# A change to a kernel

A Trainium2 kernel in raw Bass. Each change is traced through the code before it is run; then its result is given, and at the end why.

## The inputs

From the reference program:

~~~python
D_MODEL = 1024
BATCH = 1
SEQ = 256
DEPTH = 2
MIX_WIDTH = D_MODEL
N_MIX_GROUPS = 4
GROUP_WIDTH = MIX_WIDTH // N_MIX_GROUPS
HEAD_DIM = 64
N_HEADS_G = GROUP_WIDTH // HEAD_DIM
NORM_EPS = 1e-6
NEG_INF = -1e30
ROPE_THETA = 500000.0
ROPE_DIMS = HEAD_DIM // 4
RET_THETA = 10000.0
RET_CHUNK = 128
MOBA_BLOCK = 256
MOBA_TOPK = 3
SSM_D_INNER = GROUP_WIDTH
SSM_HEADDIM = 64
SSM_HEADS = SSM_D_INNER // SSM_HEADDIM
SSM_NGROUPS = 2
SSM_D_STATE = 128
SSM_CONV = 4
SSM_CHUNK = 256
SSM_CONV_CH = SSM_D_INNER + 2 * SSM_NGROUPS * SSM_D_STATE
NSA_CMP_BLOCK = 32
NSA_CMP_STRIDE = 16
NSA_CMP_HIDDEN = 256
NSA_SLC_BLOCK = 64
NSA_SLC_TOPK = 16
NSA_WINDOW = 512
NSA_FORCE_BONUS = 1e6
PEER_HEADS = 8
PEER_NKEYS = 128
PEER_EXPERTS = PEER_NKEYS * PEER_NKEYS
PEER_KEY_DIM = 128
PEER_TOPK = 16
PEER_TOKEN_BLOCK = 128
Q_BLOCK = 128
SEQ_MULTIPLE = 256
IN_COLS = sum(w for _, w in IN_SPLITS)
kernel_name = 'hybrid_ret_moba_ssd_nsa_peer'
_drawn_inputs = setup_inputs
def setup_inputs(seed: int = 0) -> dict:
    key = jax.random.key(seed)
    k = jax.random.split(key, 23)
    f32 = jnp.float32
    L = DEPTH
    def normal(kk, shape, scale):
        return scale * jax.random.normal(kk, shape, f32)
    def gain(kk, shape):
        return 1.0 + 0.05 * jax.random.normal(kk, shape, f32)
    flat_cmp = NSA_CMP_BLOCK * HEAD_DIM
    dt0 = jnp.exp(jax.random.uniform(k[7], (L, SSM_HEADS), f32, math.log(1e-3), math.log(1e-1)))
    return {
        'x': normal(k[0], (BATCH, SEQ, D_MODEL), 1.0),
        'norm_mix': gain(k[1], (L, D_MODEL)),
        'w_in': normal(k[2], (L, D_MODEL, IN_COLS), D_MODEL ** -0.5),
        'ret_norm': gain(k[3], (L, GROUP_WIDTH)),
        'ssm_conv_w': normal(k[4], (L, SSM_CONV, SSM_CONV_CH), SSM_CONV ** -0.5),
        'ssm_conv_b': normal(k[5], (L, SSM_CONV_CH), 0.02),
        'ssm_dt_bias': dt0 + jnp.log(-jnp.expm1(-dt0)),
        'ssm_a_log': jnp.log(jax.random.uniform(k[8], (L, SSM_HEADS), f32, 1.0, 16.0)),
        'ssm_d': gain(k[9], (L, SSM_HEADS)),
        'ssm_norm': gain(k[10], (L, SSM_D_INNER)),
        'nsa_pe_k': normal(k[11], (L, NSA_CMP_BLOCK, HEAD_DIM), 0.1),
        'nsa_w1_k': normal(k[12], (L, flat_cmp, NSA_CMP_HIDDEN), flat_cmp ** -0.5),
        'nsa_w2_k': normal(k[13], (L, NSA_CMP_HIDDEN, HEAD_DIM), NSA_CMP_HIDDEN ** -0.5),
        'nsa_pe_v': normal(k[14], (L, NSA_CMP_BLOCK, HEAD_DIM), 0.1),
        'nsa_w1_v': normal(k[15], (L, flat_cmp, NSA_CMP_HIDDEN), flat_cmp ** -0.5),
        'nsa_w2_v': normal(k[16], (L, NSA_CMP_HIDDEN, HEAD_DIM), NSA_CMP_HIDDEN ** -0.5),
        'w_out': normal(k[17], (L, MIX_WIDTH, D_MODEL), MIX_WIDTH ** -0.5),
        'norm_ffn': gain(k[18], (L, D_MODEL)),
        'peer_wq': normal(k[19], (L, D_MODEL, PEER_HEADS * 2 * PEER_KEY_DIM), D_MODEL ** -0.5),
        'peer_keys': normal(k[20], (L, PEER_HEADS, 2, PEER_NKEYS, PEER_KEY_DIM), PEER_KEY_DIM ** -0.5),
        'peer_u': normal(k[21], (L, PEER_EXPERTS, D_MODEL), D_MODEL ** -0.5),
        'peer_v': normal(k[22], (L, PEER_EXPERTS, D_MODEL), PEER_HEADS ** -0.5),
        'norm_final': gain(k[6], (D_MODEL,)),
    }
def setup_inputs(seed=0):
    import zlib
    import numpy as np
    out = dict(_drawn_inputs(seed))
    spreads = {}
    factors = {'nsa_pe_k': 4.192}
    for name, (base, spread) in spreads.items():
        noise = np.random.default_rng([zlib.crc32(name.encode()), seed]).standard_normal(out[name].shape)
        drawn = base * np.exp(spread * noise) if base else spread * noise
        out[name] = jnp.asarray(drawn.astype(out[name].dtype))
    for name, factor in factors.items():
        out[name] = (out[name] * factor).astype(out[name].dtype)
    return out
~~~

## The kernel

This version passes the check below. Parts that the changes do not touch are left out, as marked.

~~~python
from contextlib import ExitStack
import numpy as np
import concourse.bass as bass
from concourse import mybir
F32 = mybir.dt.float32
F32R = mybir.dt.float32r
F16 = mybir.dt.float16
U32 = mybir.dt.uint32
ALU = mybir.AluOpType
ACT = mybir.ActivationFunctionType
AX = mybir.AxisListType
P = 128
DEPTH, SEQ, D = 2, 256, 1024
TT = SEQ // P
DC = D // P
HD, NH = 64, 4
GW = HD * NH
# ... lines 18 to 23 left out
CHUNKS = CMP_LEN * HD // P
# ... lines 25 to 60 left out
GATE, DT, K_WIN, V_WIN, K_CMP, V_CMP, K_SLC, V_SLC = 0, 12, 128, 192, 256, 320, 384, 448
NSA_Q, MOBA_Q, MOBA_K, MOBA_V, RET_Q, RET_K, RET_V, RET_G, SSM_Z = (256 * i for i in range(2, 11))
YW = 11 * 256
CONSTS = {}
_at = 0
for _name, _width in (("ident", 128), ("tri", 384), ("negk", 384), ("negq", 384), ("gamma", 16),
# ... lines 67 to 79 left out
def shape_constants():
# ... lines 81 to 86 left out
    put("ident", np.eye(P))
# ... lines 88 to 94 left out
    put("gamma", np.concatenate([np.exp(rise), np.exp(-rise) * HD ** -0.5], 2))
# ... lines 96 to 99 left out
        both = [np.concatenate([co, co], 1), np.concatenate([-si, si], 1)]
        return [b.reshape(TT, P, n).transpose(1, 0, 2) for b in both]
    cr, sr = rope(HD, 10000.0)
# ... lines 103 to 125 left out
class Signals:
    def __init__(self, sem):
# ... lines 128 to 148 left out
        self.roped = sem("roped")
        self.da_ready = sem("da_ready")
        self.tr_done = sem("tr_done")
        self.tr_evac = sem("tr_evac")
# ... lines 153 to 176 left out
        self.o_ready = sem("o_ready")
        self.w_done = sem("w_done")
        self.w_used = sem("w_used")
        self.w_mul = sem("w_mul")
        self.pair_done = sem("pair_done")
        self.vlo_ready = sem("vlo_ready")
def program(nc, x_t, stream, params, consts, w_last, out_t):
    ctx = ExitStack()
    with ctx:
        def sb(name, shape, dt=F32):
            return ctx.enter_context(nc.sbuf_tensor(name, shape, dt))
        x_in = [ctx.enter_context(nc.semaphore(f"x_in{k}")) for k in range(4)]
        cn_in = ctx.enter_context(nc.semaphore("cn_in"))
        stored = ctx.enter_context(nc.semaphore("stored"))
        wf_in = ctx.enter_context(nc.semaphore("wf_in"))
        f_var = ctx.enter_context(nc.semaphore("f_var"))
        f_rs = ctx.enter_context(nc.semaphore("f_rs"))
        f_step = ctx.enter_context(nc.semaphore("f_step"))
        f_out = ctx.enter_context(nc.semaphore("f_out"))
        s_ones = ctx.enter_context(nc.semaphore("s_ones"))
        id_in = ctx.enter_context(nc.semaphore("id_in"))
        p_sq = ctx.enter_context(nc.semaphore("p_sq"))
        dt_abs = ctx.enter_context(nc.semaphore("dt_abs"))
        dt_one = ctx.enter_context(nc.semaphore("dt_one"))
        dt_ln = ctx.enter_context(nc.semaphore("dt_ln"))
        hid_tr = ctx.enter_context(nc.semaphore("hid_tr"))
# ... lines 203 to 209 stand in the diff
        vb_ready = ctx.enter_context(nc.semaphore("vb_ready"))
        acs_done = ctx.enter_context(nc.semaphore("acs_done"))
        cs_ready = ctx.enter_context(nc.semaphore("cs_ready"))
        cs_exp = ctx.enter_context(nc.semaphore("cs_exp"))
        xc_ready = ctx.enter_context(nc.semaphore("xc_ready"))
        seg_exp = ctx.enter_context(nc.semaphore("seg_exp"))
        rt_sub = ctx.enter_context(nc.semaphore("rt_sub"))
        rt_exp = ctx.enter_context(nc.semaphore("rt_exp"))
        rt_tr = ctx.enter_context(nc.semaphore("rt_tr"))
        g_rs = ctx.enter_context(nc.semaphore("g_rs"))
        cs_done = ctx.enter_context(nc.semaphore("cs_done"))
        dve_step = ctx.enter_context(nc.semaphore("dve_step"))
        def signals_of(layer):
            return Signals(lambda name: ctx.enter_context(nc.semaphore(f"{name}_{layer}")))
        signals = [signals_of(layer) for layer in range(DEPTH)]
        X = sb("X", [P, TT, D])
        WF = sb("WF", [P, D])
        ring = sb("ring", [P, SLOTS, PIECE])
        HX = sb("HX", [P, 2, DC, SEQ], F32R)
        HH, HL = HX[:, 0, :, :], HX[:, 1, :, :]
        WH = sb("WH", [P, 2, PIECE], F32R)
        WL = sb("WL", [P, 2, PIECE], F32R)
        G = sb("G", [P, KEYS, SEQ])
        CN = sb("CN", [P, NCONST])
        PR = sb("PR", [P, NPARAM])
        ones = sb("ones", [P, P])
        DG = sb("DG", [P, TT, P])
        NS = sb("NS", [P, 16])
        ssum = NS[:, 0:4].rearrange("p (t h) -> p t h", t=TT)
        mean, root, rs, nt = (NS[:, i:i + TT] for i in (4, 6, 8, 10))
# ... lines 240 to 243 left out
        STG = sb("STG", [P, 2, 2, SEQ])
        SQ = sb("SQ", [P, TT, D])
        PS = ctx.enter_context(nc.psum_tensor("PS", [P, 8, 512], F32))
        def cn(name, lo=0, hi=None):
            a, b = CONSTS[name]
            return CN[:, a + lo:(b if hi is None else a + hi)]
        def pr(name, lo=0, hi=None):
            a, b = PARAMS[name]
            return PR[:, a + lo:(b if hi is None else a + hi)]
        ident = cn("ident")
        Gf = G[:, :, :].rearrange("p e t -> p (e t)")
        used = [0]
        def region(width):
            lo = used[0]
            used[0] += width
            assert used[0] <= KEYS * SEQ
            return Gf[:, lo:lo + width]
        Y = region(TT * YW).rearrange("p (t n) -> p t n", t=TT)
        XC = region(6 * SEQ).rearrange("p (b n) -> p b n", b=6)
        XS = region(TT * GW).rearrange("p (t n) -> p t n", t=TT)
        XDT = region(TT * GW).rearrange("p (t n) -> p t n", t=TT)
        T = region(12 * SEQ).rearrange("p (b n) -> p b n", b=12)
        TQ_NSA, TQ_MOBA, TK_MOBA, TQ_RET, TK_RET, TK_WIN, TK_SLC = 0, 2, 4, 6, 8, 10, 11
        SC4 = [region(NH * 384).rearrange("p (h n) -> p h n", h=NH) for _ in range(2)]
        PT = [region(NH * 384).rearrange("p (h n) -> p h n", h=NH) for _ in range(2)]
        SEG = region(NH * 384).rearrange("p (h n) -> p h n", h=NH)
        GS = region(2 * 384).rearrange("p (g n) -> p g n", g=2)
# ... lines 271 to 277 stand in the diff
        BL = region(2 * CHUNKS * 32).rearrange("p (s j c) -> p s j c", s=2, j=CHUNKS)
        HV = region(2 * 2 * P).rearrange("p (s b h c) -> p s b h c", s=2, b=2, h=NH)
        HID = region(2 * 2 * P).rearrange("p (s n) -> p s n", s=2)
        KC = region(CPAD)
        VB = region(GW).rearrange("p (h n) -> p h n", h=NH)
        CS = region(TT * NH * CPAD).rearrange("p (t h c) -> p t h c", t=TT, h=NH)
        CP = region(TT * P).rearrange("p (t n) -> p t n", t=TT)
        SM = region(256)
        _s = [0]
        def small(n):
            lo = _s[0]
            _s[0] += n
            assert _s[0] <= 256
            return SM[:, lo:lo + n]
        mx = small(8)
        negm = [small(8) for _ in range(3)]
        rsum = [small(8) for _ in range(3)]
        rinv = [small(8) for _ in range(3)]
        cmx, csum, cinv = small(8), small(8), small(8)
        gate = small(24)
# ... lines 298 to 305 stand in the diff
        QT = late(0, 4096).rearrange("p (b n) -> p b n", b=16)
        S = late(4096, 4096).rearrange("p (t b n) -> p t b n", t=TT, b=16)
        CAND = [late(8192 + 2048 * t, 2048).rearrange("p (h n) -> p h n", h=HEADS) for t in range(TT)]
        EQ = late(0, 2048).rearrange("p (h k a) -> p h k a", h=HEADS, k=TOPK)
        EQ2 = late(2048, 2048).rearrange("p (h k a) -> p h k a", h=HEADS, k=TOPK)
        V16 = late(14336, 512).rearrange("p (t b k) -> p t b k", t=TT, b=16)
        I16 = late(14848, 512).rearrange("p (t b k) -> p t b k", t=TT, b=16).bitcast(U32)
        VC = late(15360, 256).rearrange("p (t h k) -> p t h k", t=TT, h=HEADS)
        PC = late(15616, 256).rearrange("p (t h k) -> p t h k", t=TT, h=HEADS).bitcast(U32)
        late_s = late(15872, 512)
        PAB = late_s[:, 0:128].bitcast(U32).rearrange("p (h k) -> p h k", h=HEADS)
        esum = late_s[:, 128:144]
        RT = late(12544, 768).rearrange("p (t k n) -> p t k n", t=TT, k=3)
        iota_ps = PS[:, 3, 0:TOPK]
        v_ps = PS[:, 3, 16:16 + P].rearrange("p (h k) -> p h k", h=HEADS)
        i_ps = PS[:, 3, 256:256 + 2 * P].rearrange("p (h e k) -> p e h k", h=HEADS, e=2)
        O2 = OH[:, :, 0:OW]
        O1 = OH[:, :, OW:OW + 2 * P]
        iota3 = IOB[:, 0:3 * IW].rearrange("p (a b) -> p a b", a=3)
        iota1 = IOB[:, 3 * IW:3 * IW + P]
        w_whole = PS[:, 2:4, 3 * P:4 * P]
        w_part = [PS[:, 2:4, a * P:(a + 1) * P] for a in range(2)]
        GH, GL = HH, HL
        bank = [PS[:, b, :] for b in range(8)]
        def h_part(k, c):
            return bank[H_BANK[k][c // 2]][:, c % 2 * SEQ:(c % 2 + 1) * SEQ]
        with nc.Block() as block:
            @block.sync
            def _(sp):
# ... lines 335 to 337 left out
                sp.dma_start(cn("ident"), consts[:, 0:P]).then_inc(id_in, 16)
# ... lines 339 to 374 left out
            def _(pool):
                for layer in range(DEPTH):
# ... lines 377 to 384 left out
                    for q, n in enumerate(pieces):
# ... lines 386 to 416 left out
            def _(pe):
                for layer in range(DEPTH):
# ... lines 419 to 423 left out
                    def spin(o, n):
                        for _ in range(n):
# ... lines 426 to 437 left out
                    def by_column(u, b, first=0):
                        for k in range(2):
# ... lines 440 to 443 left out
                            for i, c in enumerate(range(DC)):
# ... lines 445 to 485 left out
                    sets = [0]
                    def turn(blocks):
                        k = sets[0]
                        if k >= 2:
                            pe.wait_ge(L.tr_evac, k - 1)
                        for i, b in enumerate(blocks):
                            mm = nc.tensor.transpose(bank[2 + k % 2][:, i * P:(i + 1) * P], b, ident)
                        mm.then_inc(L.tr_done, 1)
                        sets[0] += 1
                    def columns(c):
                        return [Y[:, t, c + i * P:c + (i + 1) * P] for i in range(2) for t in range(TT)]
# ... lines 497 to 502 left out
                        if a_first:
                            nc.tensor.matmul(o[:, 0:128], a[:, 0:P], b[:, 0:P], start=True, stop=True)
                            mm = nc.tensor.matmul(o[:, 128:384], a[:, P:SEQ], b[:, 0:SEQ], start=True, stop=True)
                        else:
                            nc.tensor.matmul(o[:, 0:256], a[:, 0:P], b[:, 0:SEQ], start=True, stop=True)
                            mm = nc.tensor.matmul(o[:, 256:384], a[:, P:SEQ], b[:, P:SEQ], start=True, stop=True)
                        mm.then_inc(L.sc_done, 1)
                        scored[0] += 1
                    def half(block, h):
                        return T[(h % 2) * HD:(h % 2) * HD + HD, block, :]
                    def values(weights, v, b=6):
                        for h in range(NH):
                            w, vh = weights(h), v(h)
                            nc.tensor.matmul(bank[b][:, h * HD:(h + 1) * HD], w[:, 0:P], vh[0], start=True, stop=True)
                            o = bank[b][:, 256 + h * HD:256 + (h + 1) * HD]
                            nc.tensor.matmul(o, w[:, P:2 * P], vh[0], start=True, stop=False)
                            mm = nc.tensor.matmul(o, w[:, 2 * P:3 * P], vh[1], start=False, stop=True)
                        mm.then_inc(L.pv_done, 1)
                    def y_values(c, step):
                        return lambda h: [Y[:, t, c + h * step:c + h * step + HD] for t in range(TT)]
                    def turn_group(buf, g):
                        for h in range(NH):
                            pe.wait_ge(L.exp_done, 8 * g + 2 * h + 2)
                            turn([buf[:, h, i * P:(i + 1) * P] for i in range(3)])
                    if layer == 0:
                        pe.wait_ge(s_ones, 1)
                        spin(h_part(0, 0)[:, 0:P], 13)
# ... lines 530 to 538 stand in the diff
                    pe.wait_ge(L.roped, 2)
                    turn(columns(NSA_Q))
                    for g in range(2):
                        scores(XC[:, 2 + g, :], XC[:, 4 + g, :], False)
                    def compress(m):
                        i, k = m // 4, m % 4
                        if k == 0:
                            pe.wait_ge(padded, 2 * layer + 1)
                            pe.wait_ge(L.blocks_ready, i + 1)
                        w = piece(slot_of_w1(m)).rearrange("p (j m) -> p j m", j=CHUNKS // 4)
                        for j in range(CHUNKS // 4):
                            mm = nc.tensor.matmul(bank[7][32 * j:32 * j + 32, i * 256:(i + 1) * 256],
                                                  BL[:, i, CHUNKS // 4 * k + j, :], w[:, j, :],
                                                  start=(k == 0), stop=(k == 3), tile_position=(0, 32 * j))
                        mm.then_inc(L.piece_done, 1)
                    def two_scores(key, h):
                        for i in (h, h + 1):
                            scores(half(TQ_NSA + i // 2, i), half(key, i), True)
                    dta_t = dta.rearrange("p (t h) -> p t h", t=TT)
                    tri = cn("tri")
                    def acr(pair):
                        for i in range(2):
                            h = 2 * pair + i
                            nc.tensor.matmul(bank[6][:, i * SEQ:(i + 1) * SEQ], DA[:, 0, h, :], tri[:, 0:SEQ],
                                             start=True, stop=False)
                            mm = nc.tensor.matmul(bank[6][:, i * SEQ + P:(i + 1) * SEQ], DA[:, 1, h, :],
                                                  tri[:, SEQ:SEQ + P], start=False, stop=True)
                        mm.then_inc(L.acr_done, 1)
                    project(11, (0,))
                    pe.wait_ge(L.tr_evac, 4)
# ... lines 569 to 598 left out
                    values(lambda h: SEG[:, h, :], lambda h: [XDT[:, t, h * HD:(h + 1) * HD] for t in range(TT)])
                    project(14, (1,))
                    compress(7)
                    pe.wait_ge(L.tr_evac, 8)
# ... lines 603 to 609 left out
                    pe.wait_ge(L.roped, 3)
                    turn(columns(MOBA_Q))
                    turn(columns(MOBA_K))
# ... lines 613 to 617 left out
                    for b in range(2):
                        mm = nc.tensor.matmul(bank[7][:, 96:160], HV[:, 1, b, :, :].rearrange("p h c -> p (h c)"),
                                              pr("w2v", b * HD, (b + 1) * HD), start=(b == 0), stop=(b == 1))
                    mm.then_inc(kcvc_done, 1)
                    pe.wait_ge(L.tr_evac, 14)
# ... lines 623 to 631 left out
                    for h in range(NH):
                        for t in range(TT):
                            at_ = 256 + (2 * t + h // 2) * CPAD
                            mm = nc.tensor.matmul(bank[7 - h % 2][:, at_:at_ + CPAD],
                                                  half(TQ_NSA + h // 2, h)[:, t * P:(t + 1) * P],
                                                  KC[(h % 2) * HD:(h % 2) * HD + HD, :], start=True, stop=True)
# ... lines 638 to 640 left out
                    pe.wait_ge(L.roped, 4)
                    turn(columns(RET_Q))
                    turn(columns(RET_K))
                    project(17, (0,))
                    pe.wait_ge(cs_exp, layer + 1)
                    turn([CS[:, t, :, :].rearrange("p h c -> p (h c)") for t in range(TT)])
                    pe.wait_ge(L.tr_evac, 16)
# ... lines 648 to 650 left out
                    pe.wait_ge(L.tr_evac, 17)
# ... lines 652 to 658 left out
                    values(lambda h: SC4[1][:, h, :], y_values(RET_V, HD), 7)
                    pe.wait_ge(L.tr_evac, 21)
                    pe.wait_ge(L.pv_evac, 4)
                    values(lambda h: PT[0][:, h, :], y_values(MOBA_V, HD))
                    def m_turn(k, ready, n):
# ... lines 664 to 667 left out
                        for i in range(2):
                            for t in range(TT):
                                at = (2 * i + t) * P
                                mm = nc.tensor.transpose(bank[2 + k % 2][:, at:at + P],
                                                         M[:, t, (c + i) * P:(c + i + 1) * P], ident)
# ... lines 673 to 797 left out
                    for k in range(3):
                        for t in range(TT):
                            o = bank[k][:, t * P:(t + 1) * P] if k < 2 else w_whole[:, t, :]
                            mm = nc.tensor.transpose(o, RT[:, t, k, :], ident)
# ... lines 802 to 857 left out
            def _(act):
# ... lines 859 to 865 left out
                for layer in range(DEPTH):
# ... lines 867 to 883 left out
                    def take(n, next_too=True):
# ... lines 885 to 893 left out
                        dst = Y[:, :, c:c + 256]
# ... lines 895 to 903 left out
                    def taken(dst, width=512):
                        k = turned[0]
                        act.wait_ge(L.tr_done, k + 1)
# ... lines 907 to 910 left out
                    def exps(g, buf, heads=range(NH)):
                        act.wait_ge(L.negm_ready, g + 1)
                        for h in heads:
                            for t in range(TT):
                                s = buf[:, h, 0:P] if t == 0 else buf[:, h, P:3 * P]
                                k = t * NH + h
                                nc.scalar.activation(s, s, ACT.Exp, bias=negm[g][:, k:k + 1], scale=HD ** -0.5,
                                                     accum_out=rsum[g][:, k:k + 1]).then_inc(L.exp_done, 1)
                    def probabilities(buf):
                        for h in range(NH):
                            taken(buf[:, h, :], 384).then_inc(L.tr_evac, 1)
# ... lines 922 to 928 left out
                    rough_root(mean, root, L.var_ready, L.rs_ready, 1)
# ... lines 930 to 942 left out
                    act.wait_ge(L.tr_done, 1)
                    for s in range(2):
                        nc.scalar.copy(K2[0:HD, s, :], bank[2][0:HD, s * SEQ:(s + 1) * SEQ])
                        cp = nc.scalar.copy(K2[HD:P, s, 0:SEQ - 1], bank[2][HD:P, s * SEQ + 1:(s + 1) * SEQ])
                    cp.then_inc(L.tr_evac, 1)
                    turned[0] += 1
                    taken(T[:, TK_WIN:TK_WIN + 2, :]).then_inc(L.tr_evac, 1)
# ... lines 950 to 956 left out
                    nc.scalar.activation(gate.rearrange("p (t k) -> p t k", t=TT), Y[:, :, GATE:GATE + 12],
# ... lines 958 to 960 left out
                    taken(XS[:, :, :]).then_inc(L.tr_evac, 1)
                    taken(T[:, TQ_NSA:TQ_NSA + 2, :]).then_inc(L.tr_evac, 1)
# ... lines 963 to 989 left out
                    taken(T[:, TQ_MOBA:TQ_MOBA + 2, :]).then_inc(L.tr_evac, 1)
                    taken(T[:, TK_MOBA:TK_MOBA + 2, :]).then_inc(L.tr_evac, 1)
# ... lines 992 to 995 left out
                    taken(T[:, TQ_RET:TQ_RET + 2, :]).then_inc(L.tr_evac, 1)
                    taken(T[:, TK_RET:TK_RET + 2, :]).then_inc(L.tr_evac, 1)
                    act.wait_ge(cs_ready, layer + 1)
                    nc.scalar.activation(CS[:, :, :, :], CS[:, :, :, :], ACT.Exp, scale=HD ** -0.5).then_inc(cs_exp, 1)
                    upper(2 * PROJ.index(17) + 1)
                    taken(CP[:, :, :], 256).then_inc(L.tr_evac, 1)
# ... lines 1002 to 1017 left out
                    rough_root(rvar, rroot, L.g_var, g_rs, 1)
                    rough_root(gvar, groot[:, 0:4], L.g_var, g_rs, 2)
# ... lines 1020 to 1031 left out
                    rough_root(mean, root, L.var_ready, L.rs_ready, 2)
# ... lines 1033 to 1156 left out
                        high_g((s + 1) % SLOTS, s + 1)
                    def rounds_out(lo, hi):
                        with act.Fori(lo, hi) as r:
                            for s in range(SLOTS):
                                high_v(r, s)
                                high_g((s + 1) % SLOTS, r * SLOTS + (s + 1))
                    rounds_out(1, HK // SLOTS - 1)
                    act.wait_ge(L.pair_done, HK // 2)
                    rounds_out(HK // SLOTS - 1, TILES // SLOTS - 1)
                    for s in range(SLOTS):
                        high_v0(TILES - SLOTS + s)
                        if s < SLOTS - 1:
                            high_g(s + 1, TILES - SLOTS + s + 1)
                    nc.scalar.activation(NS[:, 12:13], ident[:, 0:1], ACT.Sqrt)
                    for k in range(4):
                        squares(k // 2, k % 2, 4 + k + 1)
                act.wait_ge(f_var, 1)
                nc.scalar.activation(root, mean, ACT.Sqrt).then_inc(f_rs, 1)
            @block.vector
            def _(dve):
                nc.vector.memset(ones[:, :], 1.0).then_inc(s_ones, 1)
                n = [0]
                for layer in range(DEPTH):
                    L = signals[layer]
                    last = signals[layer - 1]
                    def step(ins):
                        n[0] += 1
# ... lines 1184 to 1189 stand in the diff
                        return V.scalar_tensor_tensor(out=r, in0=t, scalar=1.5, in1=r, op0=ALU.add, op1=ALU.mult)
                    def add_x(t, h, b):
                        V.tensor_tensor(X[:, t, h * 512:h * 512 + 512], X[:, t, h * 512:h * 512 + 512], bank[b],
                                        ALU.add).then_inc(L.x_added, 1)
                    def norm(k, weight):
                        if k == 1:
                            dve.wait_ge(L.sq_ready, 4)
                        elif layer > 0:
                            dve.wait_ge(last.sq_ready, 8)
                        else:
                            dve.wait_ge(p_sq, 4)
                            dve.wait_ge(id_in, 16)
                        V.scalar_tensor_tensor(out=mean, in0=ssum[:, :, 0], scalar=EPS, in1=ssum[:, :, 1], op0=ALU.add,
                                               op1=ALU.add).then_inc(L.var_ready, 1)
                        dve.wait_ge(L.var_ready, k + 1)
                        dve.wait_ge(L.rs_ready, k + 1)
                        step(V.reciprocal(rs, root))
                        step(newton(mean, rs, nt))
                        for t in range(TT):
                            V.tensor_scalar(DG[:, t, :], ident, rs[:, t:t + 1], None, ALU.mult).then_inc(L.diag_ready, 1)
                        if k == 0:
                            dve.wait_ge(L.s_par, 16)
                        for c in range(DC):
                            if c % 2 == 0:
                                dve.wait_ge(L.hh_ready, (DC + N_OUT) * k + c + 2)
                            V.scalar_tensor_tensor(out=HL[:, c, :], in0=h_part(k, c), scalar=pr(weight, c, c + 1),
                                                   in1=HH[:, c, :].bitcast(F32), op0=ALU.mult,
# ... lines 1217 to 1231 left out
                    def rope(y, cos, sin, half, heads):
# ... lines 1233 to 1240 left out
                        return V.tensor_tensor(y, a, b, ALU.add)
                    def gated(k, col):
                        dve.wait_ge(L.z_exp, k + 2)
                        V.scalar_tensor_tensor(out=TB[:, 512 * k:512 * k + 512].rearrange("p (t n) -> p t n", t=TT),
                                               in0=bank[(len(PROJ) - 2 + k) % 2].rearrange("p (t n) -> p t n", t=TT),
                                               scalar=1.0, in1=Y[:, :, col:col + GW], op0=ALU.add,
                                               op1=ALU.mult).then_inc(silu_done, 1)
                    def masked(buf, first, hs):
                        for h in hs:
                            dve.wait_ge(L.sc_done, first + h + 1)
                            V.tensor_tensor(buf[:, h, :], bank[4 + h % 2][:, 0:384], cn("negq"), ALU.add).then_inc(L.sc_evac, 1)
                    def maxima(g, buf, first):
# ... lines 1253 to 1255 left out
                        V.tensor_scalar(negm[g], mx, -(HD ** -0.5), None, ALU.mult).then_inc(L.negm_ready, 1)
                    def heads(flat):
                        return flat.rearrange("p (t h d) -> p t h d", t=TT, h=NH)
                    def columns(f8):
                        return bc(f8.rearrange("p (t h) -> p t h", t=TT), 3, HD)
                    def m_part(c):
                        return M[:, :, c:c + GW].rearrange("p t (h d) -> p t h d", h=NH)
                    def nsa_factor(g, kind):
                        dve.wait_ge(L.exp_done, 8 * g + 8)
                        step(V.reciprocal(rinv[g], rsum[g]))
# ... lines 1266 to 1270 left out
                    norm(0, "norm_mix")
                    if layer == 0:
                        dve.wait_ge(cn_in, 16)
                        nc.vector.tensor_copy(iota3[:, :, 0:IC], cn("iota").rearrange("p (a b) -> p a b", a=3))
                        step(nc.vector.tensor_copy(iota1, cn("iota", 0, P)))
                    conv = pr("conv_w", 0, 30)
                    step(V.tensor_scalar(conv, conv, 0.5, None, ALU.mult))
                    w = pr("conv_w").rearrange("p (b j) -> p b j", b=6)
                    for u in range(N_XBC):
                        dve.wait_ge(L.piece_done, 2 * u + 2)
                        src = bank[u % 2].rearrange("p (k n) -> p k n", k=2)
                        for k in range(2):
                            b = 2 * u + k
                            ins = V.tensor_scalar(XC[:, b, :], src[:, k, :], w[:, b, CONV - 1:CONV],
                                                  pr("conv_b", b, b + 1), ALU.mult, ALU.add)
                        step(ins)
                        for late in range(1, CONV):
                            for k in range(2):
                                b = 2 * u + k
                                ins = V.scalar_tensor_tensor(out=XC[:, b, late:SEQ], in0=src[:, k, 0:SEQ - late],
                                                             scalar=w[:, b, CONV - 1 - late:CONV - late],
                                                             in1=XC[:, b, late:SEQ], op0=ALU.mult, op1=ALU.add)
                            if late < CONV - 1:
                                step(ins)
                            else:
                                ins.then_inc(L.conv_ready, 1)
# ... lines 1297 to 1306 stand in the diff
                    V.tensor_tensor(dte, dtx, dtz, ALU.min).then_inc(dt_abs, 1)
                    dve.wait_ge(L.tr_evac, 1)
                    for s, pe_name in enumerate(("pe_k", "pe_v")):
                        k2 = K2[:, s, :].rearrange("p (c j e) -> p e j c", e=2, j=CMP_STRIDE // 2)
                        for hi in range(2):
                            src = k2[:, 0, :, hi:hi + NCMP]
                            ins = V.tensor_tensor(BL[:, s, 8 * hi:8 * hi + 8, 0:NCMP], src,
                                                  bc(pr(pe_name, 8 * hi, 8 * hi + 8), 2, NCMP), ALU.add)
                            if hi == 1:
                                ins.then_inc(L.blocks_ready, 1)
                    for u in range(N_XBC):
                        dve.wait_ge(conv_tanh, N_XBC * layer + u + 1)
                        ins = V.scalar_tensor_tensor(out=XC[:, 2 * u:2 * u + 2, :],
                                                     in0=bank[4 + u].rearrange("p (k n) -> p k n", k=2), scalar=1.0,
                                                     in1=XC[:, 2 * u:2 * u + 2, :], op0=ALU.add, op1=ALU.mult)
                    ins.then_inc(xc_ready, 1)
                    dve.wait_ge(L.evac, 3)
                    rope(Y[:, :, NSA_Q:NSA_Q + GW].rearrange("p t (b n) -> p t b n", n=HD)[:, :, :, 0:ROPE16],
                         cn("c16"), cn("s16"), ROPE16 // 2, NH).then_inc(L.roped, 1)
                    dve.wait_ge(dt_exp, 2 * layer + 1)
                    V.tensor_scalar(dtu, dte, 1.0, None, ALU.add).then_inc(dt_one, 1)
                    dve.wait_ge(dt_one, layer + 1)
                    step(V.tensor_scalar(dtd, dtu, -1.0, None, ALU.add))
                    step(V.tensor_scalar(dtz, dtd, 0.0, None, ALU.is_equal))
                    step(V.tensor_tensor(dtd, dtd, dtz, ALU.add))
                    step(V.reciprocal(dtd, dtd))
# ... lines 1333 to 1336 left out
                    step(V.tensor_tensor(dtl, dtl, dtz, ALU.add))
# ... lines 1338 to 1340 left out
                    step(V.tensor_tensor(dtx, dtx, dtl, ALU.add))
# ... lines 1342 to 1346 left out
                    def decays(pair):
                        dve.wait_ge(L.acr_done, pair + 1)
                        for i in range(2):
                            h = 2 * pair + i
                            V.scalar_tensor_tensor(out=SEG[:, h, 0:256], in0=bank[6][:, i * SEQ:(i + 1) * SEQ],
                                                   scalar=acs[:, h:h + 1], in1=cn("negk", 0, 256),
                                                   op0=ALU.subtract, op1=ALU.add)
                            V.scalar_tensor_tensor(out=SEG[:, h, 256:384], in0=bank[6][:, i * SEQ + P:(i + 1) * SEQ],
                                                   scalar=acs[:, 4 + h:5 + h], in1=cn("negk", 256, 384),
                                                   op0=ALU.subtract, op1=ALU.add).then_inc(L.seg_ready, 1)
                    def rope_ret(k):
                        y = Y[:, :, RET_Q + k * GW:RET_Q + k * GW + GW].rearrange("p t (b n) -> p t b n", n=HD)
                        step(rope(y, cn("cr"), cn("sr"), HD // 2, NH))
                        g = cn("gamma").rearrange("p (t b) -> p t b", t=TT)[:, :, k * NH:k * NH + NH]
                        return V.tensor_tensor(y, y, bc(g, 3, HD), ALU.mult)
# ... lines 1362 to 1369 left out
                    step(V.tensor_scalar(gate, gate, 1.0, None, ALU.add))
                    step(V.reciprocal(gate, gate))
# ... lines 1372 to 1377 left out
                    dve.wait_ge(L.tr_evac, 3)
# ... lines 1379 to 1381 left out
                    rope(Y[:, :, MOBA_Q:MOBA_Q + 2 * GW].rearrange("p t (b n) -> p t b n", n=HD)[:, :, :, 0:ROPE16],
                         cn("c16"), cn("s16"), ROPE16 // 2, 2 * NH).then_inc(L.roped, 1)
# ... lines 1384 to 1387 left out
                    step(V.tensor_tensor(heads(yb), heads(XS[:, :, :].rearrange("p t n -> p (t n)")),
                                         bc(bc(pr("ssm_d"), 2, HD), 1, TT), ALU.mult))
                    dve.wait_ge(L.roped, 3)
# ... lines 1391 to 1393 left out
                    V.tensor_tensor(ya, bank[6].rearrange("p (t n) -> p t n", t=TT), yb.rearrange("p (t n) -> p t n", t=TT),
                                    ALU.add).then_inc(L.pv_evac, 1)
                    dve.wait_ge(L.evac, 8)
                    rope_ret(1).then_inc(L.roped, 1)
# ... lines 1398 to 1402 left out
                    V.tensor_tensor(VB[:, :, :], bc(bank[7][:, 96:160], 1, NH), bc(cn("blkd"), 2, HD),
# ... lines 1404 to 1407 left out
                    dve.wait_ge(L.roped, 4)
# ... lines 1409 to 1411 left out
                    step(V.tensor_tensor(m_part(768), m_part(768), heads(TA[:, 0:512]), ALU.add))
                    cs_e = CS[:, :, :, :].rearrange("p t (i e) c -> p e t i c", e=2)
                    dve.wait_ge(cs_done, 2 * layer + 2)
                    for e in range(2):
                        V.tensor_tensor(cs_e[:, e], bank[7 - e][:, 256:384].rearrange("p (t i c) -> p t i c", t=TT, i=2),
                                        bc(cn("cmpneg").rearrange("p (t c) -> p t c", t=TT), 2, 2), ALU.add).then_inc(L.b6_free, 1)
# ... lines 1418 to 1423 left out
                    step(V.tensor_reduce(csum, cs8, AX.X, ALU.add))
                    step(V.reciprocal(cinv, csum))
# ... lines 1426 to 1428 left out
                    for h in range(NH):
                        dve.wait_ge(L.sc_done, 15 + h)
                        V.tensor_tensor(SC4[1][:, h, :], bank[4 + h % 2][:, 0:384], cn("tri"),
                                        ALU.mult).then_inc(L.sc_evac, 1)
                    dve.wait_ge(L.pv_done, 4)
                    V.tensor_tensor(heads(TA[:, 0:512]), heads(bank[6]), columns(cinv), ALU.mult).then_inc(L.pv_evac, 1)
                    dve.wait_ge(L.pv_evac, 4)
                    V.tensor_tensor(m_part(768), m_part(768), heads(TA[:, 0:512]), ALU.add).then_inc(L.m_ready, 1)
                    gated(1, SSM_Z)
                    dve.wait_ge(L.pv_evac, 4)
                    dve.wait_ge(silu_done, 2 * layer + 2)
                    ra, rb = TB[:, 1024:1536], TB[:, 1536:2048]
                    dve.wait_ge(L.pv_done, 5)
                    V.tensor_copy(ra, bank[7]).then_inc(L.pv_evac, 1)
                    dve.wait_ge(L.pv_evac, 5)
                    step(V.tensor_tensor(rb, ra, ra, ALU.mult))
                    step(V.tensor_reduce(rvar, rb.rearrange("p (k n) -> p k n", n=HD), AX.X, ALU.add))
                    V.tensor_scalar(rvar, rvar, 1.0 / HD, EPS, ALU.mult, ALU.add).then_inc(L.g_var, 1)
                    step(V.tensor_tensor(ya, ya, TB[:, 512:1024].rearrange("p (t n) -> p t n", t=TT), ALU.mult))
                    lower_m(0)
                    step(V.tensor_tensor(yb.rearrange("p (t n) -> p t n", t=TT), ya, ya, ALU.mult))
                    step(V.tensor_reduce(gvar, yb.rearrange("p (k n) -> p k n", n=P), AX.X, ALU.add))
                    V.tensor_scalar(gvar, gvar, 1.0 / P, EPS, ALU.mult, ALU.add).then_inc(L.g_var, 1)
                    nsa_factor(2, None)
                    dve.wait_ge(L.pv_done, 6)
                    V.tensor_tensor(m_part(256), heads(bank[6]), columns(rinv[2]), ALU.mult).then_inc(L.pv_evac, 1)
                    step(V.tensor_tensor(ra, ra, TB[:, 0:512], ALU.mult))
# ... lines 1456 to 1467 stand in the diff
                    lower_m(2)
                    lower_m(3)
                    dve.wait_ge(L.piece_done, 2 * WQ0 - 1)
                    add_x(0, 0, OUT_BANK[0])
                    add_x(1, 0, OUT_BANK[2])
                    dve.wait_ge(L.half_done, 1)
                    add_x(0, 1, OUT_BANK[1])
                    dve.wait_ge(L.piece_done, 2 * WQ0)
                    add_x(1, 1, OUT_BANK[3])
                    norm(1, "norm_ffn")
                    def halves(dst, b):
                        return V.tensor_reduce(dst, bank[b].rearrange("p (a n) -> p n a", a=2), AX.X, ALU.add)
                    for k in range(2 * N_WQ):
                        dve.wait_ge(L.piece_done, 2 * WQ0 + k + 1)
                        halves(QT[:, k, :], QT_BANK[k % 4]).then_inc(L.qt_evac, 1)
                    def fold(k):
                        dve.wait_ge(L.piece_done, U0 + k + 1)
                        halves(G[:, k, :], WIDE_BANK[k % 4]).then_inc(L.folded, 1)
                    def top16(rows, vals, idxs):
                        for r, v in zip(rows, vals):
                            ins = V.max(v[:, 0:8], r)
                        step(ins)
                        for r, v, i in zip(rows, vals, idxs):
                            V.max_index(i[:, 0:8], v[:, 0:8], r)
                            ins = V.match_replace(r, v[:, 0:8], r, -3e38)
                        step(ins)
# ... lines 1494 to 1506 left out
                    for t in range(TT):
# ... lines 1508 to 1511 left out
                        step(V.tensor_tensor(CAND[t].rearrange("p h (a b) -> p h a b", a=TOPK),
                                             bc(v[:, 0], 3, TOPK), bc(v_ps, 2, TOPK), ALU.add))
# ... lines 1514 to 1518 left out
                        for e in range(2):
# ... lines 1520 to 1527 left out
                            V.tensor_reduce(RT[:, t, e, :].rearrange("p (h k) -> p h k", h=HEADS), EQ2, AX.X,
                                            ALU.add).then_inc(L.rt_ready, 1)
                            dve.wait_ge(L.rt_ready, 2 * t + e + 1)
                    dve.wait_ge(rt_exp, layer + 1)
                    for t in range(TT):
                        step(V.tensor_reduce(esum[:, 0:8], VC[:, t, :, :], AX.X, ALU.add))
                        step(V.reciprocal(esum[:, 8:16], esum[:, 0:8]))
# ... lines 1535 to 1547 left out
                    def one_hot(g):
                        for i in range(4):
# ... lines 1550 to 1552 left out
                            parts = PS[:, 2 + t // P, 0:2 * P].rearrange("p (a n) -> p a n", a=2)[:, :, t % P]
# ... lines 1554 to 1609 left out
                nc.vector.scalar_tensor_tensor(out=mean, in0=ssum[:, :, 0], scalar=EPS, in1=ssum[:, :, 1], op0=ALU.add,
                                               op1=ALU.add).then_inc(f_var, 1)
                dve.wait_ge(f_var, 1)
                dve.wait_ge(f_rs, 1)
                nc.vector.reciprocal(rs, root).then_inc(f_step, 1)
# ... lines 1615 to 1620 left out
                nc.vector.scalar_tensor_tensor(out=rs, in0=nt, scalar=1.5, in1=rs, op0=ALU.add,
# ... lines 1622 to 1628 left out
    L, k, n = w.shape
    return w.reshape(L, DC, P, n // P, P).transpose(0, 3, 2, 1, 4).reshape(L, n // P, P, PIECE)
def by_token(w):
    L = w.shape[0]
    return w.reshape(L, 2, DC // 2, P, 256).transpose(0, 1, 3, 2, 4).reshape(L, 2, P, PIECE)
def lay_out(inp):
    f = {k: np.asarray(v) for k, v in inp.items()}
    L = DEPTH
    w_in = f["w_in"]
    off, at = {}, 0
    for name, width in (("ret_q", GW), ("ret_k", GW), ("ret_v", GW), ("ret_g", GW), ("moba_q", GW), ("moba_k", GW),
                        ("moba_v", GW), ("z", GW), ("xbc", 768), ("dt", 4), ("nsa_q", GW), ("k_cmp", HD),
                        ("v_cmp", HD), ("k_slc", HD), ("v_slc", HD), ("k_win", HD), ("v_win", HD), ("gate", 12)):
# ... lines 1642 to 1645 left out
    for name, c in (("gate", GATE), ("dt", DT), ("k_win", K_WIN), ("v_win", V_WIN)):
# ... lines 1647 to 1653 left out
    for i, name in enumerate(("nsa_w1_k", "nsa_w1_v")):
# ... lines 1655 to 1657 left out
    for k, (c, _) in enumerate(M_PAIRS):
# ... lines 1659 to 1680 left out
    w2k = f["nsa_w2_k"].reshape(L, 2, P, 1, HD)
    put("w2k", np.broadcast_to(w2k, (L, 2, P, 2, HD)).transpose(0, 2, 1, 3, 4))
    put("w2v", f["nsa_w2_v"].reshape(L, 2, P, HD).transpose(0, 2, 1, 3))
# ... lines 1684 to 1700 left out
~~~

## The check

Each version is built for the chip and then run in the instruction-level simulator with its race detector on. The run must end, and the outputs must be finite and agree with the reference within bounds. A version can fail by a data race, a semaphore race, a deadlock, NaN or inf, wrong values, a read of memory that it has not written, or a refusal by the build. The simulator fills memory that was never written with NaN and refuses most reads of bytes that still belong to an earlier tile.

## Change 1, to the kernel above

~~~diff
--- before.py
+++ after.py
@@ -203,7 +203,6 @@
         padded = ctx.enter_context(nc.semaphore("padded"))
         silu_done = ctx.enter_context(nc.semaphore("silu_done"))
         conv_tanh = ctx.enter_context(nc.semaphore("conv_tanh"))
-        dup_ready = ctx.enter_context(nc.semaphore("dup_ready"))
         dt_exp = ctx.enter_context(nc.semaphore("dt_exp"))
         kcvc_done = ctx.enter_context(nc.semaphore("kcvc_done"))
         kc_ready = ctx.enter_context(nc.semaphore("kc_ready"))
@@ -271,7 +270,6 @@
         DA = region(TT * NH * P).rearrange("p (t h n) -> p t h n", t=TT, h=NH)
         Mf = region(TT * D)
         M = Mf.rearrange("p (t n) -> p t n", t=TT)
-        DUP = region(TT * 6 * P).rearrange("p (t b e n) -> p t b e n", t=TT, b=6, e=2)
         TA = region(1024)
         TB = region(2048)
         K2 = region(2 * SEQ).rearrange("p (s n) -> p s n", s=2)
@@ -298,8 +296,9 @@
         dtx, dte, dtu, dtl, dtd, dtz, dta = (small(8) for _ in range(7))
         avec = small(4)
         acs = small(8)
-        gvar, grs = small(4), small(4)
-        rvar, rrs, gnt, rroot, groot = (small(8) for _ in range(5))
+        grs = small(4)
+        rrs, rroot, groot = (small(8) for _ in range(3))
+        rvar, rnt, gvar, gnt = PS[:, 7, 0:8], PS[:, 7, 8:16], PS[:, 7, 16:20], PS[:, 7, 20:24]
         rbase = 64 * SEQ
         def late(lo, width):
             return Gf[:, rbase + lo:rbase + lo + width]
@@ -530,9 +529,20 @@
                     h_turn(0)
                     for n in (0, 1, 2, 3, 4, 5):
                         project(n)
-                    pe.wait_ge(dup_ready, 2 * layer + 2)
-                    turn([DUP[:, t, b, :, :].rearrange("p e n -> p (e n)") for b in (2, 3) for t in range(TT)])
-                    turn([DUP[:, t, b, :, :].rearrange("p e n -> p (e n)") for b in (0, 4) for t in range(TT)])
+                    def turn_twice(cs):
+                        k = sets[0]
+                        if k >= 2:
+                            pe.wait_ge(L.tr_evac, k - 1)
+                        for i, (c, t) in enumerate([(c, t) for c in cs for t in range(TT)]):
+                            for e in range(2):
+                                mm = nc.tensor.matmul(bank[2 + k % 2][HD * e:HD * e + HD, i * P:(i + 1) * P],
+                                                      Y[:, t, c:c + HD], ident, start=True, stop=True,
+                                                      tile_position=(0, HD * e))
+                        mm.then_inc(L.tr_done, 1)
+                        sets[0] += 1
+                    pe.wait_ge(L.roped, 1)
+                    turn_twice((K_CMP, V_CMP))
+                    turn_twice((K_WIN, K_SLC))
                     project(6)
                     pe.wait_ge(xc_ready, layer + 1)
                     turn([XC[:, b, t * P:(t + 1) * P] for t in range(TT) for b in range(2)])
@@ -1184,6 +1194,10 @@
                         ins.then_inc(dve_step, 1)
                         dve.wait_ge(dve_step, n[0])
                     V = nc.vector
+                    def newton_ps(v, r, t):
+                        step(V.scalar_tensor_tensor(out=t, in0=v, scalar=-0.5, in1=r, op0=ALU.mult, op1=ALU.mult))
+                        step(V.tensor_tensor(t, t, r, ALU.mult))
+                        return V.scalar_tensor_tensor(out=r, in0=t, scalar=1.5, in1=r, op0=ALU.add, op1=ALU.mult)
                     def newton(v, r, t):
                         step(V.tensor_tensor(t, r, r, ALU.mult))
                         step(V.scalar_tensor_tensor(out=t, in0=t, scalar=-0.5, in1=v, op0=ALU.mult, op1=ALU.mult))
@@ -1297,10 +1311,6 @@
                     dve.wait_ge(L.evac, 2)
                     rope(Y[:, :, K_WIN:K_WIN + 384].rearrange("p t (b n) -> p t b n", n=P)[:, :, :, 0:ROPE16],
                          cn("c16"), cn("s16"), ROPE16 // 2, 3).then_inc(L.roped, 1)
-                    dve.wait_ge(L.roped, 1)
-                    for e in range(2):
-                        V.tensor_copy(DUP[:, :, :, e, :],
-                                      Y[:, :, K_WIN:K_WIN + 384].rearrange("p t (b n) -> p t b n", n=HD)).then_inc(dup_ready, 1)
                     x8 = dtx.rearrange("p (t h) -> p t h", t=TT)
                     step(V.tensor_tensor(x8, Y[:, :, DT:DT + NH], bc(pr("dt_bias"), 1, TT), ALU.add))
                     step(V.tensor_scalar(dtz, dtx, -1.0, None, ALU.mult))
@@ -1456,12 +1466,12 @@
                     dve.wait_ge(L.g_var, 1)
                     dve.wait_ge(g_rs, 2 * layer + 1)
                     step(V.reciprocal(rrs, rroot))
-                    step(newton(rvar, rrs, gnt))
+                    step(newton_ps(rvar, rrs, rnt))
                     V.tensor_tensor(m_part(0), heads(ra), columns(rrs), ALU.mult).then_inc(L.m_ready, 1)
                     lower_m(1)
                     dve.wait_ge(g_rs, 2 * layer + 2)
                     step(V.reciprocal(grs, groot[:, 0:4]))
-                    step(newton(gvar, grs, gnt[:, 0:4]))
+                    step(newton_ps(gvar, grs, gnt))
                     V.tensor_tensor(ya.rearrange("p t (g n) -> p t g n", g=2),
                                     ya.rearrange("p t (g n) -> p t g n", g=2),
                                     bc(grs.rearrange("p (t g) -> p t g", t=TT), 3, P), ALU.mult).then_inc(L.m_ready, 1)
~~~

### Trace

1. The hunks, in order.
- Semaphore `dup_ready` is removed.
- Region `DUP` (2·6·128 = 1536 floats) is removed from `G`, so `TA`, `TB`, `K2` and the regions after them up to `SM` move down by 1536.
- `rvar`, `gvar`, `gnt` leave `SM`. They and the new `rnt` become columns 0:8, 16:20, 20:24 and 8:16 of PSUM bank 7.
- PE: two `turn` calls on `DUP` become `turn_twice`, plain matmuls of `Y[:, t, c:c + HD]` against `ident` into banks 2 and 3, behind `L.roped >= 1`.
- DVE: new `newton_ps`.
- DVE: `dve.wait_ge(L.roped, 1)` and the two `DUP` copies go.
- DVE: both late `newton` calls become `newton_ps`, with `rnt` and `gnt` as scratch.

2. Layout. The regions and `small` calls only shrink, and the `late` offsets hang on `rbase`, which is unchanged. The moved regions keep their names and their writers.

3. Does `turn_twice` give the same data? The old blocks b = 2, 3, 0, 4 of width 64 start at `K_WIN` = 128, so at columns 256, 320, 128 and 384. These are `K_CMP`, `V_CMP`, `K_WIN`, `K_SLC`. The order is column outer and `t` inner in both versions. The stationary operand is [128, 64] and the moving one is `ident` [128, 128], so the output is the [64, 128] transpose. It is written at partitions 0:64 for e = 0 and 64:128 for e = 1, which reproduces the doubled block.

4. Is it legal? The Trainium skill, "TensorE: Matmul & The Clock Gate", states that the column of the tile position must equal the output's start partition. `tile_position=(0, HD * e)` gives 0 and 64, matching the slice `HD * e:HD * e + HD`. Each matmul has `start=True, stop=True`, so a later one clears bits only, and nothing accumulates on the earlier columns. If `sets[0]` is 0 here, as the Scalar read of `bank[2]` behind `tr_done >= 1` indicates, the calls use bank 2 and then bank 3, one `tr_done` each, as before.

5. Are the reads of `Y` ordered? The rope waits on `L.evac >= 2` and raises `L.roped` to 1. The next increment is the NSA rope, a later DVE instruction on the same FIFO queue, so the value 1 is reached by the first rope. PE's wait on 1 covers the rope writes and, through the DVE wait, the Scalar evacuation.

6. The removed `dve.wait_ge(L.roped, 1)`. It held later DVE work until the first rope's last instruction was complete. The next instruction writes `dtx`, reads `Y[:, :, DT:DT + NH]` (columns 12:16, outside the rope's 128:512) and is wrapped in `step`. The body of `rope` is left out, so its scratch buffers cannot be named. Several `step` waits lie before the next rope.

7. Bank 7 before the new tenants. `values(..., y_values(RET_V, HD), 7)` writes all 512 columns and raises `pv_done` to 5. DVE waits for 5, copies `bank[7]` into `ra`, then waits `pv_evac >= 5`. Only then does `tensor_reduce(rvar, ...)` write columns 0:8. The copy has finished by that point, and `rvar` is written before its first read. PE's next `values` call uses the default bank 6.

8. Operand rules. The Trainium skill, "PSUM — Partial Sum Buffer", allows a Vector instruction at most one tensor input from PSUM, and PSUM writes of 4-byte types.
- `newton_ps` line 1 reads `v` (PSUM) and `r` (SBUF).
- Line 2 reads `t` (PSUM) and `r`.
- Line 3 reads `t` and `r`.

All are fp32 with one PSUM input. The result is r·(1.5 − 0.5·v·r·r), the same as `newton`. `rnt` and `gnt` are written by line 1 before line 2 reads them, with `step` between. The shapes are 8 against 8 and 4 against 4.

9. Can Scalar and Vector now be in bank 7 together? The PSUM page states that any two engines on the same bank and quadrant at once collide, also on disjoint columns, and that guards go by bank. All four small tensors span 128 partitions of bank 7. The Scalar calls are `rough_root(rvar, rroot, L.g_var, g_rs, 1)` and `rough_root(gvar, groot[:, 0:4], L.g_var, g_rs, 2)`. The body is left out. Its arguments name the source, the destination, a semaphore that DVE raises, a semaphore that DVE awaits, and a count.

10. The DVE stream by hand, layer 0.
- `tensor_scalar(rvar, ...)` raises `g_var` to 1, which releases the Scalar read of `rvar`, bank 7 columns 0:8.
- `step(tensor_tensor(ya, ...))`, `lower_m(0)` and `step(tensor_tensor(yb, ...))` follow.
- `step(V.tensor_reduce(gvar, ...))` writes bank 7 columns 16:20.
- `tensor_scalar(gvar, gvar, ...)` reads and writes them and raises `g_var` to 2.
- The first printed wait on `g_rs` comes only later: `dve.wait_ge(g_rs, 2 * layer + 1)`.

The `step` waits count DVE's own `dve_step`. The definition of `lower_m` is left out. A wait in it on Scalar work after the first `rough_root` would close this pair, but none is printed. On the printed lines, the Scalar read of `rvar` and the DVE writes of `gvar` are unordered in one bank.

11. The second pair. After `g_rs >= 1`, DVE runs `reciprocal(rrs, rroot)` and then `newton_ps(rvar, rrs, rnt)`, which reads columns 0:8 and writes 8:16. The Scalar read of `gvar` was released at `g_var` = 2 and is known complete only at `g_rs` = 2. `dve.wait_ge(g_rs, 2 * layer + 2)` stands after `lower_m(1)`, beyond that Newton step. Between the two lie `nsa_factor(2, None)`, whose `exp_done >= 24` wait sits after `g_var` = 2, and `pv_done >= 6`. They would order the pair only if Scalar issued those steps after both `rough_root` calls. In that case `g_rs` would be 2 already. The Scalar lines around the calls are left out. In SBUF these were distinct addresses and needed no order, which fits the passing code waiting on 1 alone.

12. Later users of bank 7. The values of `OUT_BANK`, `H_BANK` and `QT_BANK` are left out. If the output projection, which consumes `M` parts as they become ready, accumulates in bank 7, PE would meet the Newton steps there as well. This stays open.

13. Weighing. The transposes, the semaphore removal and the operand forms close in steps 3 to 8. What remains is Scalar reading bank 7 while Vector writes other columns of it, with no printed wait between them (step 10, and probably step 11). This is first met at the end of layer 0's mixer. The bytes are disjoint, so the values in a simulation would stay right, and the failure depends on the detector treating the bank as the unit. A closing wait inside `lower_m` or the unprinted Scalar lines is the main route to a pass. The forecast is a PSUM bank conflict reported as a data race.

Verdict before the run: it fails with a data race (chance of passing: 22 in 100).

### Result

The version failed with a data race.

~~~text
PsumBankConflict: PSUM bank conflict (core 0): DVE WRITE(PS) and the earlier Activation READ(PS) both use PSUM bank 7, partitions 0-31, and nothing orders them: the earlier instruction is Activation instruction #120 and engine DVE is only synchronized with Activation instructions through #119.
Prior Instruction I-6580 : ACT Activation wait:S[g_var_0]>=1 out=[dt.float32@G_set+29424:[[32768, 128], [1, 8]]] in=[dt.float32@PS_set+3584:[[4096, 128], [1, 8]], 0, 1, 0] func=ActivationFunctionType.Sqrt  update:S[g_rs]++1
Current Instruction I-9223 : DVE TensorReduce wait:S[dve_step]>=55 out=[dt.float32@PS_set+3600:[[4096, 128], [1, 4]]] in=[dt.float32@G_set+23296:[[32768, 128], [128, 4], [1, 128]]] op=AluOpType.add axis=AxisListType.X  update:S[dve_step]++1
~~~

## Trying a fix

Step 10 found it: Activation #120 reads `rvar` (PS_set+3584), and the DVE TensorReduce writes `gvar` (PS_set+3600) in bank 7, known only through #119. The reduce needs `g_rs` at `2 * layer + 1`; step 11's pair needs `2 * layer + 2` before `newton_ps(rvar, rrs, rnt)`.

~~~diff
--- before.py
+++ after.py
@@ -1458,4 +1458,5 @@
                     lower_m(0)
                     step(V.tensor_tensor(yb.rearrange("p (t n) -> p t n", t=TT), ya, ya, ALU.mult))
+                    dve.wait_ge(g_rs, 2 * layer + 1)
                     step(V.tensor_reduce(gvar, yb.rearrange("p (k n) -> p k n", n=P), AX.X, ALU.add))
                     V.tensor_scalar(gvar, gvar, 1.0 / P, EPS, ALU.mult, ALU.add).then_inc(L.g_var, 1)
@@ -1465,5 +1466,5 @@
                     step(V.tensor_tensor(ra, ra, TB[:, 0:512], ALU.mult))
                     dve.wait_ge(L.g_var, 1)
-                    dve.wait_ge(g_rs, 2 * layer + 1)
+                    dve.wait_ge(g_rs, 2 * layer + 2)
                     step(V.reciprocal(rrs, rroot))
                     step(newton_ps(rvar, rrs, rnt))
~~~

Each wait puts a Scalar read of bank 7 before the next Vector access there. Neither closes a circle: the first read needs `g_var` at 1 and follows #119, already synchronized; the adjacent second call needs `g_var` at 2, raised before the later wait. Each layer adds two to `g_rs`. The main risk is the output projection or another left-out user of bank 7, hidden so far. It seems less likely than a pass. Chance of passing: 79 in 100.

The patched version passed the check.

The run confirms that the two waits are enough for the detector and close no circle in either layer; a chip was not run. It does not show that the second wait was needed, since the left-out Scalar lines may already have ordered the pair of step 11. The forecast's count for `g_var` at the second call rested on the left-out body of `rough_root`. The patch cures the fault and keeps the whole change, but gives up the overlap of the Scalar reads with the Vector work held behind them. Returning `rvar` and `gvar` to SBUF would also mend it.

## Why change 1 failed

The Trainium skill, "PSUM — Partial Sum Buffer", decides the case: two engines on one bank and 32-partition quadrant at once collide, even on disjoint columns. Before the change both tensors were separate `small` slices of SBUF, where the same waits were enough because distinct addresses needed no order.

On a chip, whenever the two instructions overlap, that page reports a collision error, wrong reads and status 1004; a chip was not run.

The trace in hindsight. Step 10 decided it, under the rule of step 9. Both rested on the left-out bodies of `rough_root` and `lower_m`; the message shows the Sqrt reading PSUM directly and no wait in `lower_m(0)` covering it. The second pair, in step 11, was not reported. The failing run stopped at the first, so whether the old waits left the second unordered stays open; the patched version orders it in any case. The patched version keeps `turn_twice`, all four tensors in bank 7 and the Newton steps there, so its pass bears out steps 3 to 6 and settles the doubt of step 12 for the simulator. Step 6 rested on the left-out `rope` body.

To carry over. When small scratch tensors move from SBUF into columns of one PSUM bank, list every engine that touches that bank and find what orders each cross-engine pair of accesses that share a 32-partition quadrant, since disjoint columns in one bank and quadrant still collide.
